# A change to a kernel

A Trainium2 kernel in raw Bass. Each change is traced through the code before it is run; then its result is given, and at the end why.

## The inputs

From the reference program:

~~~python
D_MODEL = 1024
BATCH = 1
SEQ = 512
DEPTH = 1
GRID_W = 64
CTX_LEN = 256
RMS_EPS = 1e-6
D_MIX = 2 * D_MODEL
HEAD_DIM = 64
SSD_WIDTH = D_MIX // 2
SSD_HEADS = SSD_WIDTH // HEAD_DIM
SSD_GROUPS = 4
SSD_HPG = SSD_HEADS // SSD_GROUPS
SSD_STATE = 128
SSD_CONV = 5
SSD_CHUNK = 128
SSD_CONV_DIM = SSD_WIDTH + 2 * SSD_GROUPS * SSD_STATE
HY_WIDTH = D_MIX - SSD_WIDTH
HY_HEADS = HY_WIDTH // HEAD_DIM
HY_ORDER = 2
HY_SHORT = 3
HY_EMB = 33
HY_BANDS = (HY_EMB - 1) // 2
HY_HIDDEN = 64
HY_TARGET = 1e-2
HY_FAST_DECAY = 0.3
HY_SLOW_DECAY = 1.5
HY_MAX_DECAY = math.log(HY_TARGET) / HY_FAST_DECAY
HY_MIN_DECAY = math.log(HY_TARGET) / HY_SLOW_DECAY
PEER_HEADS = 8
PEER_KEYS = 128
PEER_EXPERTS = PEER_KEYS * PEER_KEYS
PEER_TOPK = 16
PEER_DKEY = 256
PEER_BLOCK = 128
OFF_XBC = SSD_WIDTH
OFF_DT = OFF_XBC + SSD_CONV_DIM
OFF_HY = OFF_DT + 2 * SSD_HEADS
D_IN_PROJ = OFF_HY + (HY_ORDER + 1) * HY_WIDTH
DEPTH_2 = 2
N_EVEN = (DEPTH_2 + 1) // 2
N_ODD = DEPTH_2 // 2
def setup_inputs(seed=0):
    out = dict(first_inputs(seed))
    for name, value in second_inputs(seed + 1).items():
        if name != "x":
            out[name + "_2"] = value
    return out
def setup_inputs(seed=0):
    import zlib
    import numpy as np
    out = dict(_drawn_inputs(seed))
    spreads = {}
    factors = {'ssd_d': 2.803}
    for name, (base, spread) in spreads.items():
        noise = np.random.default_rng([zlib.crc32(name.encode()), seed]).standard_normal(out[name].shape)
        drawn = base * np.exp(spread * noise) if base else spread * noise
        out[name] = jnp.asarray(drawn.astype(out[name].dtype))
    for name, factor in factors.items():
        out[name] = (out[name] * factor).astype(out[name].dtype)
    return out
~~~

## The kernel

This version passes the check below. Parts that the changes do not touch are left out, as marked.

~~~python
import concourse.bass as bass
from concourse import mybir
# ... lines 3 to 8 stand in the diff
AX = mybir.AxisListType
class Queues:
    def __init__(self, nc, ctx):
        self.nc, self.ctx = nc, ctx
# ... lines 13 to 15 left out
        self.pend = {e: {} for e in self.q}
        for e in ("tensor", "vector", "scalar", "gpsimd"):
            self.sem(e)
    def sem(self, name):
        if name not in self.sems:
            self.sems[name] = self.ctx.enter_context(self.nc.semaphore("s_" + name))
            self.count[name] = 0
        return self.sems[name]
    def _waits(self, eng, deps):
        want = dict(self.pend[eng])
        self.pend[eng] = {}
# ... lines 27 to 35 left out
        for s, v in want.items():
            if v > self.seen[eng].get(s, 0):
                self.seen[eng][s] = v
                self.q[eng].append(("w", self.sems[s], v))
    def op(self, eng, fn, deps, inc=True):
# ... lines 41 to 45 left out
        self.q[eng].append(("o", fn, self.sems[eng], 1))
# ... lines 47 to 53 left out
    def P(self, fn, *deps, inc=True):
        return self.op("tensor", fn, deps, inc)
    def D(self, out, in_, name, *deps, eng="sync"):
        self.sem(name)
        self._waits(eng, deps)
        self.count[name] += 16
        self.q[eng].append(("o", lambda e: e.dma_start(out, in_), self.sems[name], 16))
        return (name, self.count[name])
    def barrier(self, *engines):
        for e in engines or ("tensor", "vector", "scalar", "gpsimd"):
            for s in ("tensor", "vector", "scalar", "gpsimd"):
                if self.count[s]:
                    self.pend[e][s] = self.count[s]
    def emit(self):
# ... lines 68 to 77 left out
        block.vector(lambda e: run(e, self.q["vector"]))
# ... lines 79 to 85 stand in the diff
    ("sinf", 2), ("hy_fb", 16), ("hy_norm", 8), ("norm2", 8), ("final_norm", 8), ("ln_g", 48), ("ln_b", 48),
# ... lines 87 to 93 left out
    at, out = 0, {}
# ... lines 95 to 99 left out
CST, NCST = layout(CST_COLS)
# ... lines 101 to 113 left out
class Program:
    def __init__(self, nc, T, stages, dumps=None):
        self.nc, self.T, self.stages, self.dumps = nc, T, stages, dumps
# ... lines 117 to 127 stand in the diff
        at, m = CST[name]
        return self.v(self.cst0 + at + k, m if n is None else n)
    def bank(self):
        b = self.nb
        self.nb = (self.nb + 1) % 8
        assert not self.busy[b], "bank in use"
        self.busy[b] = True
        return b
# ... lines 136 to 164 stand in the diff
        if op1 is None:
# ... lines 166 to 169 left out
    def cp(self, out, a, *deps, eng="vector"):
        return self.Q.op(eng, lambda e: e.tensor_copy(out, a), deps)
    def act(self, out, a, f, *deps, bias=0.0, scale=1.0):
        return self.Q.A(lambda e: e.activation(out, a, f, bias=bias, scale=scale), *deps)
# ... lines 174 to 179 left out
    def dump(self, name, ap, *deps):
        if self.dumps is not None:
            self.Q.barrier("gpsimd")
            o = self.nc.dram_tensor("dump_" + name, tuple(ap.shape), F32, kind="ExternalOutput").ap()
            t = self.Q.D(o, ap, "dump", deps, eng="gpsimd")
            for e in ("vector", "scalar", "tensor", "sync"):
                self.Q.pend[e]["dump"] = t[1]
            self.outtok = t
            self.dumps.append("dump_" + name)
    def begin(self):
# ... lines 190 to 213 stand in the diff
        t = self.ts(out, self.PS[b][:, 0:n], scale, ALU.mult, eps, ALU.add, deps)
# ... lines 215 to 217 left out
    def sumsq(self, srcs, n, sq, lhs, deps):
        b = self.bank()
        used = [None, None]
        for k, s in enumerate(srcs):
            q = self.v(sq + 512 * (k % 2), n)
# ... lines 223 to 229 stand in the diff
            b = self.bank()
            for k in range(nt):
                t = self.mm(self.PS[b][:, 0:n], ones, srcs[k], k == 0, k == nt - 1, deps[k], self.free[b])
            nd = [self.stt(dsts[k], self.PS[b][:, 0:n], -1.0 / (128 * nt), srcs[k], ALU.mult, ALU.add, t) for k in range(nt)]
            self.done(b, nd[-1])
            srcs, deps = dsts, nd
        b, t = self.sumsq(srcs, n, wk, ones, deps)
        r = self.v(wk + 1024, n)
        t = self.rstd(b, n, 1.0 / (128 * nt), eps, r, t)
        out = []
        for k in range(nt):
# ... lines 241 to 246 stand in the diff
        t = self.act(e, x, ACT.Abs, deps)
# ... lines 248 to 259 left out
    def modulation(self):
        sc = self.al(16)
# ... lines 262 to 271 stand in the diff
        self.done(b, t)
        for i, (a, nm) in enumerate(((8, "norm1"), (56, "norm1"), (32, "norm2"))):
            self.stt(self.v(self.COL + 8 * i, 8), self.v(self.MOD + a, 8), 1.0, self.prm(nm, 0, 8), ALU.add, ALU.mult, t)
        self.Q.barrier()
    def col(self, i, k):
        return self.v(self.COL + 8 * i + k, 1)
    def mod(self, m, k):
# ... lines 279 to 290 stand in the diff
        WDT = self.al(256)
        XNC = WKB
        xc = CHB
# ... lines 294 to 310 stand in the diff
                t = self.mm(PS[b][:, 32 * tt:32 * tt + 32], xnt(k, tt), self.v(WDT + 32 * k, 32), k == 0, k == 7, tw, self.free[b])
# ... lines 312 to 317 left out
        ta = self.act(self.v(S1, 32), self.prm("a_log", 0, 32), ACT.Exp, t)
        ta = self.ts(self.v(S1, 32), self.v(S1, 32), -1.0, ALU.mult, None, None, ta)
# ... lines 320 to 339 left out
        for o in range(16):
            ctx_too = o < 12
# ... lines 342 to 348 stand in the diff
            self.done(bs[0], t)
# ... lines 350 to 372 left out
        self.Q.barrier()
# ... lines 374 to 382 left out
        for d, order in ((0, (4, 5, 0, 1, 2)), (1, (5, 4, 3, 2, 1))):
# ... lines 384 to 413 left out
        self.Q.barrier("gpsimd", "vector")
# ... lines 415 to 420 left out
        self.Q.barrier()
# ... lines 422 to 425 left out
        for o in range(8):
# ... lines 427 to 470 left out
            ty = self.stt(y, y, self.prm("ssd_d", o), PS[by][:, :], ALU.mult, ALU.add, ty)
# ... lines 472 to 484 stand in the diff
                y = self.v(CHX + 512 * o, 512)
# ... lines 486 to 491 left out
            for o in (2 * g, 2 * g + 1):
                y = self.v(CHX + 512 * o, 512)
                t1 = self.stt(y, y, self.prm("ssd_norm", o), r, ALU.mult, ALU.mult, t)
# ... lines 495 to 502 stand in the diff
# ... lines 503 to 512 left out
    def shortconv(self, o, dst, wk, wst, deps=()):
        i = self.sc
        self.sc = (self.sc + 1) % 2
        b = self.bank()
        tok = self.group([self.PS[b][:, :]], [self.xn], 8, self.free[b])
        p = wk + 514 * i
        t = self.act(self.v(p + 1, 512), self.PS[b][:, :], ACT.Copy, tok, wst[i])
        self.done(b, t)
        t = self.ts(dst, self.v(p, 512), self.prm("hy_sw", o), ALU.mult, self.prm("hy_sb", o), ALU.add, t, deps)
        for j in (1, 2):
            t = self.stt(dst, self.v(p + j, 512), self.prm("hy_sw", 24 * j + o), dst, ALU.mult, ALU.add, t)
        wst[i] = t
        return t
    def sine(self, x, k, f, *deps):
# ... lines 527 to 529 left out
        for part in (6.28125, 0.0019350051879882812, 3.0199159819567e-07):
# ... lines 531 to 551 stand in the diff
        h = self.A[0:64, H2:H2 + 512]
# ... lines 553 to 555 left out
        for i, (w, r) in enumerate(((self.A[0:33, W12:W12 + 64], self.A[0:33, ZP:ZP + 512]),
# ... lines 557 to 560 left out
# ... lines 561 to 575 stand in the diff
            for half in range(2):
                self.Q.barrier("scalar")
# ... lines 578 to 599 left out
                for f in range(4):
# ... lines 601 to 621 left out
# ... lines 622 to 628 stand in the diff
                            tm = self.mm(PS[b][:, :], self.v(YF + 2048 * j + 512 * f + 128 * cc, 128),
                                         self.v(TB + 4096 + 2048 * j + 512 * f, 512), f == 0 and j == 0, f == 3 and j == 1, t4, self.free[b])
# ... lines 631 to 640 stand in the diff
                t = self.cp(hp.rearrange("p (r w) -> p r w", r=8), h.rearrange("p (w r) -> p r w", r=8), wkw)
                th = self.cp(h, hp, t, wh)
                wkw = [wkw, th]
                self.Q.barrier("tensor")
# ... lines 645 to 647 left out
        SQ, R = HF, HF + 1024
        self.Q.barrier()
        self.Q.barrier("sync")
        wr = [None, None]
        for o in range(8):
            vv = self.v(VC + 512 * o, 512)
            r = self.v(R + 512 * (o % 2), 512)
            b, t = self.sumsq([vv], 512, SQ, self.cst("bd64"), tv[o])
            t = self.rstd(b, 512, 1.0 / 64, 1e-6, r, t, wr[o % 2])
# ... lines 657 to 665 stand in the diff
        self.dump("h1", self.v(self.HX, 4096))
        self.top = self.base
    def totok4(self, SRC, DST, o, t):
        b = self.bank()
        for c in range(4):
            t1 = self.tr(self.PS[b][:, 128 * c:128 * c + 128], self.v(SRC + 512 * o + 128 * c, 128), t, self.free[b])
        d3 = self.v(DST, 4096).rearrange("p (c x) -> p c x", c=4)
        self.ut = self.cp(d3[:, :, 128 * o:128 * o + 128], self.PS[b][:, :].rearrange("p (c x) -> p c x", c=4), t1)
        self.done(b, self.ut)
# ... lines 675 to 691 stand in the diff
            tok = self.group([PS[b][:, :]], [hn], 8, nt, self.free[b])
# ... lines 693 to 695 left out
        Q.barrier("vector")
# ... lines 697 to 701 left out
        for tt in range(4):
# ... lines 703 to 758 left out
        Q.barrier()
        Q.barrier("sync")
        self.dump("et", self.v(ET, 1536))
        self.top = mark
# ... lines 763 to 765 left out
        wab, wst, tgw = [None] * 16, [None, None], []
        for t0 in range(0, 512, 4):
# ... lines 768 to 780 left out
            if t0 % 64 == 60:
# ... lines 782 to 815 stand in the diff
                    else:
                        t = self.tt(o, o, PS[b][:, :], ALU.add, tok, to[m])
                    if p == 0 and m == 0:
                        to = [None] * 8
                    to[m] = t
                    self.done(b, t)
                wv[p % 2] = tok
# ... lines 823 to 837 stand in the diff
            b = self.bank()
            tok = self.group([self.PS[b][:, :]], [src], K, deps, self.free[b])
            t = self.stt(self.H(o), self.PS[b][:, :], factor / self.ALPHA, self.H(o), ALU.mult, ALU.add, tok)
# ... lines 841 to 870 stand in the diff
        t = self.ts(dst, self.v(p, 512), self.prm(w, o), ALU.mult, self.prm(bias, o), ALU.add, t, deps)
        for j in (1, 2, 3):
            t = self.stt(dst, self.v(p + j, 512), self.prm(w, nw * j + o), dst, ALU.mult, ALU.add, t)
        wst[i] = t
# ... lines 875 to 880 stand in the diff
        tw = Q.D(self.v(RGW, 1024), T["rgw"], "rgw", eng="sync")
        tw2 = Q.D(self.v(WIF, 64), T["w_if"], "rgw", eng="sync")
        mark = self.top
        U, R, I_, GX = self.al(2048), self.al(2048), self.al(2048), self.al(2048)
        self.sc = 0
        z = [self.ms(self.v(PW + 515 * i, 3), 0.0) for i in range(2)]
        wst = [z, z]
# ... lines 888 to 891 left out
        tu = [self.conv4(self.v(U + 512 * o, 512), PW, wst, "rg_cw", 4, o, "rg_cb") for o in range(4)]
# ... lines 893 to 899 stand in the diff
        for g, dst, bias in ((0, R, "rg_ba"), (1, I_, "rg_bx")):
# ... lines 901 to 922 left out
        Q.barrier()
        self.top = mark
        QK, VT, SO, G4, GBC, EM = self.al(4096), self.al(2048), self.al(2048), self.al(4096), self.al(1024), self.al(1024)
        DW = self.al(2048)
        BC = SM + 16
# ... lines 928 to 957 left out
# ... lines 958 to 964 stand in the diff
            for c in range(4):
                t1 = self.tr(PS[b][:, 128 * c:128 * c + 128], self.v(VC + 512 * o + 128 * c, 128), t, self.free[b])
            tv = self.cp(self.v(VT, 2048).rearrange("p (c x) -> p c x", c=4)[:, :, 128 * o:128 * o + 128],
                         PS[b][:, :].rearrange("p (c x) -> p c x", c=4), t1)
# ... lines 969 to 975 stand in the diff
        wgb, wem, wdw, n = [None, None], [None, None], [tv] * 4, 0
        ty = []
        for h in range(4):
# ... lines 979 to 988 left out
            for j in range(4):
                N = 512 - 128 * j
# ... lines 991 to 1015 left out
            ty.append(t)
# ... lines 1017 to 1024 stand in the diff
        wr = [after, after]
# ... lines 1026 to 1039 left out
    def shifted(self, o, dst, wk, wst, mu):
# ... lines 1041 to 1047 stand in the diff
        t = self.tt(dst, self.v(p, 512), self.v(p + 1, 512), ALU.subtract, t)
        t = self.stt(dst, dst, mu, self.v(p + 1, 512), ALU.mult, ALU.add, t)
        wst[i] = t
        return t
    def tok4(self, src, dst, nt, o, deps, eng="vector"):
# ... lines 1053 to 1060 left out
    def odd(self):
        Q, PS, T = self.Q, self.PS, self.T
        YM = self.al(4096)
        WK, PW, PC = self.al(1536), self.al(1026), self.al(32)
# ... lines 1065 to 1067 left out
        R, K, KK = self.al(2048), self.al(2048), self.al(2048)
        AR, AT, BT, KT, VT = self.al(4096), self.al(2048), self.al(2048), self.al(2048), self.al(2048)
        mark = self.top
        V, LW, AV, CU = self.al(2048), self.al(2048), self.al(2048), self.al(2048)
        E1 = YM
# ... lines 1073 to 1078 stand in the diff
            t3.append(self.shifted(o, self.v(d, 512), PW, wst, self.prm("rk_mu", o)))
# ... lines 1080 to 1097 left out
        wr = [None, None]
# ... lines 1099 to 1133 left out
        for c in range(4):
# ... lines 1135 to 1141 left out
                         PS[b][:, :].rearrange("p (c x) -> p c x", c=4), ACT.Copy, t)
# ... lines 1143 to 1149 stand in the diff
            buf = bufs[sl]
            MQ, NQ, XT, X, Z, L, AU = (buf + a for a in (0, 1024, 2048, 2560, 3072, 3584, 4096))
# ... lines 1152 to 1248 left out
        Q.barrier()
        S = bufs[0]
# ... lines 1251 to 1263 left out
        ty = []
# ... lines 1265 to 1281 left out
            self.done(b, t1)
# ... lines 1283 to 1288 stand in the diff
        tw = Q.D(self.A[0:16, GB:GB + 256], T["gla_gB"], "gla", eng="scalar")
# ... lines 1290 to 1292 left out
        for at, n, f in proj:
# ... lines 1294 to 1300 stand in the diff
# ... lines 1301 to 1364 left out
        ty = []
# ... lines 1366 to 1379 left out
# ... lines 1380 to 1387 stand in the diff
    p = Program(nc, T, stages, dumps)
    with p.ctx:
# ... lines 1390 to 1394 left out
        if "inj" in T:
# ... lines 1396 to 1414 stand in the diff
        p.Q._waits("sync", [t])
        p.Q.emit()
def blocks(w):
    K, N = w.shape
    a = w.reshape(K // 128, 128, N // 128, 128).transpose(2, 0, 1, 3)
    return units(a.reshape(-1, 128, 128))
# ... lines 1421 to 1444 left out
        parts = [c, s, c.T / 512, s.T / 512]
        dft.append(np.concatenate([x.reshape(4, 128, 512).transpose(1, 0, 2).reshape(128, 2048) for x in parts], 1))
# ... lines 1447 to 1454 left out
def lay_out(I):
    I = {k: np.asarray(v) for k, v in I.items()}
# ... lines 1457 to 1459 left out
    P = {
        "c": cols(I["c"]), "cctx": cols(I["c_ctx"]), "b_mod": cols(I["b_mod"]), "norm1": cols(I["norm1"]),
        "ssd_cw": cols(I["ssd_conv_w"]), "ssd_cb": cols(I["ssd_conv_b"]), "a_log": row(I["ssd_a_log"]),
        "dt_bias": row(I["ssd_dt_bias"]), "ssd_d": cols(np.repeat(I["ssd_d"].reshape(-1), 64)),
        "ssd_norm": cols(I["ssd_norm"]), "hy_sw": cols(I["hy_short_w"]), "hy_sb": cols(I["hy_short_b"]),
        "hy_b1": pad(I["hy_b1"]), "hy_b2": pad(I["hy_b2"]),
# ... lines 1466 to 1476 left out
    prm = np.concatenate([P[n] for n, _ in PRM_COLS], 1)
# ... lines 1478 to 1480 left out
# ... lines 1481 to 1487 stand in the diff
# ... lines 1488 to 1519 left out
    T = {n: nc.dram_tensor(f"in_{n}", a.shape, F32, kind="ExternalInput").ap() for n, a in arrays.items()}
# ... lines 1521 to 1524 left out
~~~

## The check

Each version is built for the chip and then run in the instruction-level simulator with its race detector on. The run must end, and the outputs must be finite and agree with the reference within bounds. A version can fail by a data race, a semaphore race, a deadlock, NaN or inf, wrong values, a read of memory that it has not written, or a refusal by the build. The simulator fills memory that was never written with NaN and refuses most reads of bytes that still belong to an earlier tile.

## Change 1, to the kernel above

~~~diff
--- before.py
+++ after.py
@@ -3,6 +3,7 @@
 from contextlib import ExitStack
 import numpy as np
 F32 = mybir.dt.float32
+F32R = mybir.dt.float32r
 U32 = mybir.dt.uint32
 ALU = mybir.AluOpType
 ACT = mybir.ActivationFunctionType
@@ -79,7 +80,8 @@
         block.scalar(lambda e: run(e, self.q["scalar"]))
         block.gpsimd(lambda e: run(e, self.q["gpsimd"]))
         block.sync(lambda e: run(e, self.q["sync"]))
-RING = 6
+RS, RW = 3, 3
+RAW = ("w_mod",)
 PRM_COLS = [
     ("c", 8), ("cctx", 8), ("b_mod", 48), ("norm1", 8), ("ssd_cw", 80), ("ssd_cb", 16), ("a_log", 32),
     ("dt_bias", 32), ("ssd_d", 8), ("ssd_norm", 8), ("hy_sw", 72), ("hy_sb", 24), ("hy_b1", 1), ("hy_b2", 1),
@@ -117,11 +119,19 @@
         self.ctx = ExitStack()
     def al(self, n):
         at = self.top
-        self.top += n
+        self.top += (n + 7) // 8 * 8
         assert self.top <= self.size, (self.top, self.size)
         return at
     def v(self, at, n):
         return self.A[:, at:at + n]
+    def window(self, at, n):
+        if (at, n) not in self.windows:
+            self.windows[at, n] = self.nc.alloc_sbuf_tensor_at(f"R{at}_{n}", [128, n], F32R, offset=self.at0 + 4 * at)
+        self.live = [w for w in self.live if w[0] + w[1] <= at or w[0] >= at + n] + [(at, n)]
+        return self.windows[at, n][:, :]
+    def vr(self, at, n):
+        a, m = next(w for w in self.live if w[0] <= at and at + n <= w[0] + w[1])
+        return self.windows[a, m][:, at - a:at - a + n]
     def prm(self, name, k=0, n=1):
         return self.v(self.prm0 + PRM[name][0] + k, n)
     def cst(self, name, k=0, n=None):
@@ -136,29 +146,53 @@
     def done(self, b, *toks):
         self.busy[b] = False
         self.free[b] = list(toks)
-    def blk(self):
-        u, j = divmod(self.cur, 8)
-        self.cur += 1
-        return self.v(self.ring0 + 1024 * (u % RING) + 128 * j, 128), self.loaded[u], u, j == 7
-    def load_unit(self, u, *deps):
+    def load_unit(self, u):
         if u < len(self.units):
             name, i = self.units[u]
-            s = u % RING
-            self.loaded[u] = self.Q.D(self.v(self.ring0 + 1024 * s, 1024), self.T[name][i], f"ring{s}", *deps)
+            s = u % RS
+            self.loaded[u] = self.Q.D(self.v(self.st0 + 1024 * s, 1024), self.T[name][i], f"st{s}", self.st_free.get(u - RS))
+    def split_units(self, upto):
+        while self.next_split <= upto and self.next_split in self.loaded:
+            u = self.next_split
+            self.next_split += 1
+            if self.units[u][0] in RAW:
+                continue
+            st, wr = self.st0 + 1024 * (u % RS), self.wr0 + 2048 * (u % RW)
+            t = self.split(self.v(st, 1024), wr, wr + 1024, 1024, self.loaded[u], self.wr_free.get(u - RW))
+            self.splitted[u] = t
+            self.st_free[u] = t
+            self.load_unit(u + RS)
+    def split(self, src, hi, lo, n, *deps, hi_eng="scalar", lo_eng="vector"):
+        h, l = self.window(hi, n), self.window(lo, n)
+        hv = h.bitcast(F32)
+        t = self.act(h, src, ACT.Copy, deps) if hi_eng == "scalar" else self.cp(h, src, deps, eng=hi_eng)
+        return self.tt(l, src, hv, ALU.subtract, t, eng=lo_eng)
+    def released(self, u, tok):
+        self.wr_free[u] = tok
+        if self.units[u][0] in RAW:
+            self.st_free[u] = tok
+            self.load_unit(u + RS)
+        self.split_units(u + RW)
     def mm(self, out, lhsT, rhs, start, stop, *deps, inc=None):
         return self.Q.P(lambda e: e.matmul(out, lhsT, rhs, start=start, stop=stop), *deps,
                         inc=stop if inc is None else inc)
     def group(self, outs, rhss, K, *deps):
         tok = None
         for k in range(K):
-            w, loaded, u, last = self.blk()
+            u, j = divmod(self.cur, 8)
+            self.cur += 1
+            at = self.wr0 + 2048 * (u % RW) + 128 * j
+            hi, lo = self.vr(at, 128), self.vr(at + 1024, 128)
             for i, (o, r) in enumerate(zip(outs, rhss)):
-                fin = i == len(outs) - 1
-                tok = self.mm(o, w, r(k), k == 0, k == K - 1, loaded, deps,
-                              inc=fin and (k == K - 1 or last))
-            if last:
-                self.load_unit(u + RING, tok)
+                xh, xl = r(k)
+                self.mm(o, hi, xh, k == 0, False, self.splitted[u], deps, inc=False)
+                self.mm(o, hi, xl, False, False, inc=False)
+                tok = self.mm(o, lo, xh, False, k == K - 1, inc=i == len(outs) - 1 and (k == K - 1 or j == 7))
+            if j == 7:
+                self.released(u, tok)
         return tok
+    def pair(self, at, nt, w=512):
+        return lambda k: (self.vr(at + w * k, w), self.vr(at + w * (nt + k), w))
     def tt(self, out, a, b, op, *deps, eng="vector"):
         return self.Q.op(eng, lambda e: e.tensor_tensor(out, a, b, op), deps)
     def ts(self, out, a, s1, op0, s2=None, op1=None, *deps, eng="vector"):
@@ -190,24 +224,31 @@
         nc, ctx = self.nc, self.ctx
         self.Q = Queues(nc, ctx)
         self.size = 53100
-        self.A = ctx.enter_context(nc.sbuf_tensor("A", [128, self.size], F32))
+        self.at0 = (nc.sbuf_base + 63) // 64 * 64
+        self.A = nc.alloc_sbuf_tensor_at("A", [128, self.size], F32, offset=self.at0)
+        self.windows, self.live = {}, []
         self.PS = [ctx.enter_context(nc.psum_tensor(f"ps{i}", [128, 512], F32)) for i in range(8)]
         self.top, self.nb, self.busy, self.free = 0, 0, [False] * 8, [[] for _ in range(8)]
-        self.ring0 = self.al(1024 * RING)
+        self.st0 = self.al(1024 * RS)
+        self.wr0 = self.al(2048 * RW)
         self.prm0 = self.al(NPRM)
         self.cst0 = self.al(NCST)
         self.units = [(n, i + j) for n, i, m in stream_order(self.stages) for j in range(m)]
-        self.loaded, self.cur = {}, 0
+        self.loaded, self.cur, self.next_split = {}, 0, 0
+        self.st_free, self.wr_free, self.splitted = {}, {}, {}
         self.tp = self.Q.D(self.v(self.prm0, NPRM), self.T["prm"], "prm", eng="scalar")
         self.tc = self.Q.D(self.v(self.cst0, NCST), self.T["cst"], "cst", eng="scalar")
-        for u in range(RING):
+        for u in range(RS):
             self.load_unit(u)
+        self.split_units(RW - 1)
         for e in ("vector", "scalar", "tensor", "gpsimd"):
             self.Q.pend[e].update({"prm": 16, "cst": 16})
         self.MOD = self.al(96)
         self.COL = self.al(64)
         self.HX = self.al(4096)
         self.base = self.top
+        self.HR = self.base
+        self.HODD = self.base + 17960
     def H(self, k):
         return self.v(self.HX + 512 * k, 512)
     def rstd(self, b, n, scale, eps, out, *deps):
@@ -223,7 +264,7 @@
             t = self.act(q, s, ACT.Square, used[k % 2], deps[k] if isinstance(deps, list) and len(deps) == len(srcs) else deps)
             used[k % 2] = self.mm(self.PS[b][:, 0:n], lhs, q, k == 0, k == len(srcs) - 1, t, self.free[b], inc=True)
         return b, used[(len(srcs) - 1) % 2]
-    def norm(self, srcs, dsts, n, gains, shifts, eps, wk, deps, mean=False):
+    def norm(self, srcs, dsts, n, gains, shifts, eps, wk, deps, mean=False, parts=None):
         ones = self.cst("ones")
         nt = len(srcs)
         if mean:
@@ -241,6 +282,9 @@
             u = self.stt(dsts[k], srcs[k], gains[k], r, ALU.mult, ALU.mult, t)
             if shifts is not None:
                 u = self.act(dsts[k], dsts[k], ACT.Identity, u, bias=shifts[k])
+            if parts is not None:
+                u = [u, self.split(dsts[k], parts + n * k, parts + n * (nt + k), n, u,
+                                   lo_eng="gpsimd" if k % 2 else "vector")]
             out.append(u)
         return out
     def softplus(self, x, e, w, p, *deps):
@@ -262,10 +306,24 @@
         pc = self.prm("c", 0, 16).rearrange("p (a k) -> p k a", a=2)
         s = self.v(sc, 16).rearrange("p (k a) -> p k a", a=2)
         t = self.act(s, pc, ACT.Silu)
+        ROW = self.al(6144)
+        tr = []
+        for n in range(12):
+            b = self.bank()
+            for k in range(8):
+                u, j = divmod(self.cur, 8)
+                self.cur += 4
+                w = self.v(self.st0 + 1024 * (u % RS) + 128 * j, 512)
+                tok = self.mm(self.PS[b][0:2, :], self.v(sc + 2 * k, 2), w, k == 0, k == 7, self.loaded[u], t, self.free[b], inc=True)
+                if j == 4:
+                    self.released(u, tok)
+            tr.append(self.cp(self.A[0:2, ROW + 512 * n:ROW + 512 * n + 512], self.PS[b][0:2, :], tok))
+            self.done(b, tr[-1])
         b = self.bank()
         ps = self.PS[b]
         for o in range(48):
-            tok = self.group([ps[:, 2 * o:2 * o + 2]], [lambda k: self.v(sc + 2 * k, 2)], 8, t, self.free[b])
+            tok = self.Q.P(lambda e, o=o: e.transpose(ps[:, 2 * o:2 * o + 2], self.A[0:2, ROW + 128 * o:ROW + 128 * o + 128],
+                                                      self.A[0:2, self.cst0:self.cst0 + 2]), tr, self.free[b])
         m3 = self.v(self.MOD, 96).rearrange("p (a o) -> p o a", a=2)
         t = self.tt(m3, ps[:, 0:96].rearrange("p (o a) -> p o a", a=2),
                     self.prm("b_mod", 0, 48).unsqueeze(2).to_broadcast([128, 48, 2]), ALU.add, tok)
@@ -279,12 +337,14 @@
         return self.v(self.MOD + 8 * m + k, 1)
     def first(self):
         Q, PS, T = self.Q, self.PS, self.T
+        top = self.top
         self.modulation()
-        XN = self.al(4096)
+        self.top = top
         CHX = self.al(4096)
         mark = self.top
         CHB, CHC = self.al(3072), self.al(2048)
         XTOK, BTOK, XDF, HS = self.al(6144), self.al(3072), self.al(4096), self.al(8192)
+        XN = HS
         WKB = self.al(2048)
         WK = self.HX
         DT, AA, AC, DTE, ET, DW, S1, S2, S3 = (self.al(192) for _ in range(9))
@@ -294,17 +354,23 @@
         tx = Q.D(self.v(self.HX, 4096).rearrange("p (k t) -> p k t", k=8), T["xT"].rearrange("(k p) t -> p k t", p=128), "x", eng="scalar")
         tcx = Q.D(self.v(xc, 2048).rearrange("p (k t) -> p k t", k=8), T["ctxT"].rearrange("(k p) t -> p k t", p=128), "x2", eng="scalar")
         tw = Q.D(self.v(WDT, 256), T["w_dt"], "wdt", eng="scalar")
-        nt = self.norm([self.H(k) for k in range(8)], [self.v(XN + 512 * k, 512) for k in range(8)], 512,
-                       [self.col(0, k) for k in range(8)], [self.mod(0, k) for k in range(8)], 1e-6, XTOK, [tx] * 8)
-        ntc = self.norm([self.v(xc + 256 * k, 256) for k in range(8)], [self.v(XNC + 256 * k, 256) for k in range(8)], 256,
+        nt = self.norm([self.H(k) for k in range(8)], [self.v(CHX + 512 * k, 512) for k in range(8)], 512,
+                       [self.col(0, k) for k in range(8)], [self.mod(0, k) for k in range(8)], 1e-6, XTOK, [tx] * 8, parts=XN)
+        ntc = self.norm([self.v(xc + 256 * k, 256) for k in range(8)], [self.v(BTOK + 256 * k, 256) for k in range(8)], 256,
                         [self.col(1, k) for k in range(8)], [self.v(self.MOD + 48 + k, 1) for k in range(8)], 1e-6, XTOK + 1536, [tcx] * 8)
+        for k in range(8):
+            self.split(self.v(BTOK + 256 * k, 256), WKB + 256 * k, XDF + 2048 + 256 * k, 256, ntc[k])
         self.Q.barrier()
-        self.dump("xn", self.v(XN, 4096))
-        def xn(k):
-            return self.v(XN + 512 * k, 512)
-        self.xn = xn
+        self.dump("xn", self.v(CHX, 4096))
+        xnd = self.nc.dram_tensor("normed", (128, 4096), F32, kind="Internal").ap()
+        txs = Q.D(xnd, self.v(CHX, 4096), "xns", nt)
+        for e in ("scalar", "vector"):
+            Q.pend[e]["xns"] = 16
+        self.xn = self.pair(XN, 8)
+        def xnc(k):
+            return self.vr(WKB + 256 * k, 256), self.vr(XDF + 2048 + 256 * k, 256)
         def xnt(k, tt):
-            return self.v(XN + 512 * k + 128 * tt, 128) if tt < 4 else self.v(XNC + 256 * k + 128 * (tt - 4), 128)
+            return self.v(CHX + 512 * k + 128 * tt, 128) if tt < 4 else self.v(BTOK + 256 * k + 128 * (tt - 4), 128)
         b = self.bank()
         for tt in range(6):
             for k in range(8):
@@ -342,7 +408,7 @@
             i = o % 2
             bs = [self.bank()] + ([self.bank()] if ctx_too else [])
             outs = [PS[bs[0]][:, 0:512]] + ([PS[bs[1]][:, 0:256]] if ctx_too else [])
-            rh = [xn, lambda k: self.v(XNC + 256 * k, 256)][:len(bs)]
+            rh = [self.xn, xnc][:len(bs)]
             tok = self.group(outs, rh, 8, self.free[bs[0]], self.free[bs[-1]])
             pb, ab = PB + 776 * i, AB + 772 * i
             t = self.act(self.v(pb + 2, 512), PS[bs[0]][:, 0:512], ACT.Copy, tok, wpb[i])
@@ -472,13 +538,19 @@
             self.done(by, ty)
         self.Q.barrier()
         self.dump("y", self.v(CHX, 4096))
+        self.top = mark
+        XN = self.al(8192)
+        self.xn = self.pair(XN, 8)
+        XR = self.al(4096)
+        tx = Q.D(self.v(XR, 4096), xnd, "xnr", txs, eng="scalar")
+        tn = [self.split(self.v(XR + 512 * k, 512), XN + 512 * k, XN + 4096 + 512 * k, 512, tx) for k in range(8)]
         ZW, SQ, R = WK, WK + 1024, WK + 2048
         wz, wr = [None] * 2, [None, None]
         for g in range(4):
             ty = []
             for o in (2 * g, 2 * g + 1):
                 b = self.bank()
-                tok = self.group([PS[b][:, :]], [xn], 8, self.free[b])
+                tok = self.group([PS[b][:, :]], [self.xn], 8, tn, self.free[b])
                 zz = self.v(ZW + 512 * (o % 2), 512)
                 t = self.act(zz, PS[b][:, :], ACT.Silu, tok, wz[o % 2])
                 self.done(b, t)
@@ -495,8 +567,8 @@
             wr[g % 2] = t1
         self.Q.barrier()
         self.dump("ossd", self.v(CHX, 4096))
-        self.top = mark
-        self.hyena(CHX)
+        self.top = mark + 8192
+        self.hyena(CHX, mark)
     def to_tok(self, o, dl, dc, t, XTOK, BTOK):
         dst, w, at = (XTOK, 1024, 128 * o) if o < 8 else (BTOK, 512, 128 * (o - 8))
         b, b2 = self.bank(), self.bank()
@@ -531,21 +603,44 @@
             t = self.stt(x, k, -part, x, ALU.mult, ALU.add, t)
         t = self.ts(x, x, 3.1415925, ALU.min, -3.1415925, ALU.max, t)
         return self.act(x, x, ACT.Sin, t)
-    def hyena(self, OS):
+    def hyena(self, OS, low):
         Q, PS, T = self.Q, self.PS, self.T
         VC = self.al(4096)
         UT = self.al(4096)
-        mark = self.top
-        TB = self.al(8192)
-        HF = self.al(4096)
-        YF = self.al(4096)
-        KW = self.al(2048)
         WK = self.al(1028)
-        DEC, W3 = self.HX, self.HX + 2048
-        H2, XO, W12, ZP = self.al(512), self.al(1024), self.al(128), KW
+        XP = self.al(2048)
         self.sc = 0
         z = [self.ms(self.v(WK + 514 * i + a, 1), 0.0) for i in range(2) for a in (0, 513)]
         wst = [z, z]
+        xd = self.nc.dram_tensor("factors", (16, 128, 512), F32, kind="Internal").ap()
+        tv, tfac, wxp = [], [], [None] * 4
+        for o in range(24):
+            if o < 8:
+                tv.append(self.shortconv(o, self.v(VC + 512 * o, 512), WK, wst))
+                if o:
+                    self.totok4(VC, UT, o - 1, tv[o - 1])
+                continue
+            if o == 8:
+                self.totok4(VC, UT, 7, tv[7])
+            at = self.v(XP + 512 * (o % 4), 512)
+            t = self.shortconv(o, at, WK, wst, wxp[o % 4])
+            wxp[o % 4] = Q.D(xd[o - 8], at, f"xp{o % 4}", t, eng="gpsimd")
+            tfac.append(wxp[o % 4])
+        self.dump("vc", self.v(VC, 4096))
+        Q.barrier()
+        for e in ("scalar", "gpsimd"):
+            for i in range(4):
+                Q.pend[e][f"xp{i}"] = 64
+        keep = self.top
+        self.top = low
+        HF = self.al(4096)
+        YF = self.al(4096)
+        assert self.top <= keep
+        self.top = keep
+        TB = self.al(8192)
+        KW = self.al(2048)
+        DEC, W3 = self.HX, self.HX + 2048
+        H2, XO, W12, ZP = self.al(512), XP, self.al(128), KW
         tz = [Q.D(self.A[0:33, ZP:ZP + 512], T["zpos"], "hz", eng="scalar"),
               Q.D(self.A[0:33, W12:W12 + 64], T["hy_w1"], "hz", eng="scalar"),
               Q.D(self.A[0:64, W12 + 64:W12 + 128], T["hy_w2"], "hz", eng="scalar")]
@@ -561,15 +656,8 @@
             self.done(b, t)
             t = self.sine(h, kk, P64("sinf", i), t)
         th = t
-        tv = []
-        for o in range(8):
-            tv.append(self.shortconv(o, self.v(VC + 512 * o, 512), WK, wst))
-            if o:
-                self.totok4(VC, UT, o - 1, tv[o - 1])
-        self.totok4(VC, UT, 7, tv[7])
         wh = wy = wkw = None
-        self.dump("vc", self.v(VC, 4096))
-        wtb = []
+        wxo = [None] * 4
         for order in range(2):
             self.Q.barrier("scalar")
             tt = Q.D(self.v(TB, 8192), T["dft"][order], "dft", eng="scalar")
@@ -622,7 +710,7 @@
                     wkw = [t4, td2]
                 for cc in range(4):
                     o = 4 * half + cc
-                    tx1 = self.shortconv(8 * (order + 1) + o, self.v(XO + 512 * (cc % 2), 512), WK, wst)
+                    tx1 = Q.D(self.v(XO + 512 * cc, 512), xd[8 * order + o], f"xo{cc}", tfac, wxo[cc], eng="gpsimd")
                     b = self.bank()
                     for f in range(4):
                         for j in range(2):
@@ -631,10 +719,8 @@
                     vv = self.v(VC + 512 * o, 512)
                     t = self.stt(vv, vv, self.prm("hy_fb", 8 * order + o), PS[b][:, :], ALU.mult, ALU.add, tm)
                     self.done(b, t)
-                    t = self.tt(vv, vv, self.v(XO + 512 * (cc % 2), 512), ALU.mult, t, tx1)
-                    tv[o] = t
-                    if order == 0 and half == 1:
-                        pass
+                    t = self.tt(vv, vv, self.v(XO + 512 * cc, 512), ALU.mult, t, tx1)
+                    tv[o] = wxo[cc] = t
                 wy = tm
             if order == 0:
                 hp = self.A[0:64, KW:KW + 512]
@@ -657,9 +743,14 @@
             wr[o % 2] = self.stt(vv, vv, self.prm("hy_norm", o), r, ALU.mult, ALU.mult, t)
         tx = Q.D(self.v(self.HX, 4096).rearrange("p (k t) -> p k t", k=8), T["xT"].rearrange("(k p) t -> p k t", p=128), "x", eng="sync")
         src = [OS + 512 * k for k in range(8)] + [VC + 512 * k for k in range(8)]
+        assert TB + 8192 <= self.size
+        Q.barrier()
+        self.top = UT
+        OP = self.al(16384)
+        to = [self.split(self.v(src[k], 512), OP + 512 * k, OP + 8192 + 512 * k, 512, lo_eng="gpsimd" if k % 2 else "vector") for k in range(16)]
         for o in range(8):
             b = self.bank()
-            tok = self.group([PS[b][:, :]], [lambda k: self.v(src[k], 512)], 16, wr, self.free[b])
+            tok = self.group([PS[b][:, :]], [self.pair(OP, 16)], 16, to, self.free[b])
             t = self.stt(self.H(o), PS[b][:, :], self.mod(2, o), self.H(o), ALU.mult, ALU.add, tok, tx)
             self.done(b, t)
         self.Q.barrier()
@@ -675,17 +766,18 @@
         return self.ut
     def peer(self):
         Q, PS, T = self.Q, self.PS, self.T
-        HN = self.al(4096)
+        HN = self.HR
+        self.top = HN + 8192
+        dense = self.top
         ET = self.al(1536)
         mark = self.top
         QT, SK, SC, S2, CA, CB = self.al(8192), self.al(256), self.al(2048), self.al(2048), self.al(2048), self.al(2048)
         V16, I16, IF, SV, CI, CJ, EG, M8 = (self.al(256) for _ in range(8))
         WK = SC
         ts = Q.D(self.v(SK, 256), T["subk"], "subk", eng="scalar")
-        nt = self.norm([self.H(k) for k in range(8)], [self.v(HN + 512 * k, 512) for k in range(8)], 512,
-                       [self.col(2, k) for k in range(8)], [self.mod(3, k) for k in range(8)], 1e-6, WK, [None] * 8)
-        def hn(k):
-            return self.v(HN + 512 * k, 512)
+        nt = self.norm([self.H(k) for k in range(8)], [self.v(CA + 512 * k, 512) for k in range(8)], 512,
+                       [self.col(2, k) for k in range(8)], [self.mod(3, k) for k in range(8)], 1e-6, WK, [None] * 8, parts=HN)
+        hn = self.pair(HN, 8)
         tq = []
         for o in range(16):
             b = self.bank()
@@ -782,34 +874,42 @@
                 t = Q.D(gd[tg], self.v(STG + 8192 * (tg % 2), 8192), f"gw{tg % 2}", t)
                 wst[tg % 2] = t
                 tgw.append(t)
-        self.top = mark
-        OUT, GB, AC = self.al(4096), self.al(8192), self.al(8192)
+        self.top = dense
+        OUT, TM, GB, AC = self.al(4096), self.al(1024), self.al(6144), self.al(16384)
         Q.barrier("sync", "scalar", "vector", "tensor")
         gv = gd.rearrange("g i x -> i g x")
-        def load_g(g, *deps):
-            return Q.D(self.v(GB + 4096 * (g % 2), 4096).rearrange("p (g x) -> p g x", g=8), gv[:, :, 512 * g:512 * g + 512],
-                       f"gr{g % 2}", *deps)
-        wg = [load_g(0, tgw), load_g(1)]
-        ta, wv = {}, [None, None]
+        wg, rg = {}, {}
+        def load_g(n):
+            if n < 32:
+                wg[n] = Q.D(self.v(GB + 2048 * (n % 3), 2048).rearrange("p (g x) -> p g x", g=8), gv[:, :, 256 * n:256 * n + 256],
+                            f"gr{n % 3}", tgw, rg.get(n - 3))
+        for n in range(3):
+            load_g(n)
+        ta, wv, wtm = {}, [None, None], [None, None]
         for g in range(17):
             if g < 16:
-                gb = self.v(GB + 4096 * (g % 2), 4096).rearrange("p (g j t) -> p g j t", g=8, j=8)
                 ta[g] = []
                 for j in range(8):
+                    n, jj = 2 * g + j // 4, j % 4
+                    if jj == 2 and n:
+                        load_g(n + 2)
+                    gb = self.v(GB + 2048 * (n % 3), 2048).rearrange("p (g j t) -> p g j t", g=8, j=4)
                     b = self.bank()
                     tok = self.group([PS[b][:, :]], [hn], 8, self.free[b])
-                    ac = self.v(AC + 4096 * (g % 2) + 512 * j, 512)
-                    t = self.act(ac, PS[b][:, :], ACT.Gelu, tok, wv[g % 2], tgw if g == 0 else None)
+                    ac = self.v(TM + 512 * (j % 2), 512)
+                    t = self.act(ac, PS[b][:, :], ACT.Gelu, tok, wtm[j % 2], tgw if g == 0 else None)
                     self.done(b, t)
                     a3 = ac.rearrange("p (g t) -> p g t", g=8)
-                    ta[g].append(self.tt(a3, a3, gb[:, :, j, :], ALU.mult, t, wg[g % 2]))
-                if g + 2 < 16:
-                    wg[g % 2] = load_g(g + 2, ta[g][-1])
+                    t = rg[n] = self.tt(a3, a3, gb[:, :, jj, :], ALU.mult, t, wg[n])
+                    at = AC + 8192 * (g % 2) + 512 * j
+                    wtm[j % 2] = self.split(ac, at, at + 4096, 512, t, wv[g % 2], tgw if g == 0 else None,
+                                            lo_eng="gpsimd")
+                    ta[g].append(wtm[j % 2])
             if g:
                 p = g - 1
                 for m in range(8):
                     b = self.bank()
-                    tok = self.group([PS[b][:, :]], [lambda j: self.v(AC + 4096 * (p % 2) + 512 * j, 512)], 8, ta[p], self.free[b])
+                    tok = self.group([PS[b][:, :]], [self.pair(AC + 8192 * (p % 2), 8)], 8, ta[p], self.free[b])
                     o = self.v(OUT + 512 * m, 512)
                     if p == 0:
                         t = self.cp(o, PS[b][:, :], tok)
@@ -823,15 +923,18 @@
         self.dump("pe", self.v(OUT, 4096))
         tr = [self.stt(self.H(k), self.v(OUT + 512 * k, 512), self.mod(5, k), self.H(k), ALU.mult, ALU.add, to[k]) for k in range(8)]
         self.norm([self.H(k) for k in range(8)], [self.H(k) for k in range(8)], 512,
-                  [self.prm("final_norm", k) for k in range(8)], None, 1e-6, AC, tr)
+                  [self.prm("final_norm", k) for k in range(8)], None, 1e-6, AC, tr, parts=self.HR)
         Q.barrier()
         self.dump("x1", self.v(self.HX, 4096))
         self.top = self.base
     ALPHA = 4.0 ** 0.25
-    def ln(self, i, wk, deps):
+    def ln(self, i, wk, deps, parts):
         return self.norm([self.H(k) for k in range(8)], [self.H(k) for k in range(8)], 512,
                          [self.prm("ln_g", 8 * i + k) for k in range(8)], [self.prm("ln_b", 8 * i + k) for k in range(8)],
-                         1e-5 / self.ALPHA ** 2, wk, deps, mean=True)
+                         1e-5 / self.ALPHA ** 2, wk, deps, mean=True, parts=parts)
+    def split_tiles(self, src, at, nt, *deps):
+        return [self.split(self.v(src + 512 * k, 512), at + 512 * k, at + 512 * (nt + k), 512, deps,
+                           lo_eng="gpsimd" if k % 2 else "vector") for k in range(nt)]
     def add_back(self, src, K, factor, *deps):
         out = []
         for o in range(8):
@@ -841,30 +944,35 @@
             self.done(b, t)
             out.append(t)
         return out
-    def ffn(self, i):
+    def ffn(self, i, parts):
         PS = self.PS
-        HB = self.al(22 * 512)
+        self.top = self.HR + 8192
+        HB = self.al(22 * 1024)
         WK = self.al(1536)
+        TM = self.al(1024)
+        hr = self.pair(self.HR, 8)
         th = []
+        wtm = [None, None]
         for f in range(22):
             bg, bu = self.bank(), self.bank()
-            tg = self.group([PS[bg][:, :]], [self.H], 8, self.free[bg])
-            hb = self.v(HB + 512 * f, 512)
-            t = self.act(hb, PS[bg][:, :], ACT.Silu, tg)
+            tg = self.group([PS[bg][:, :]], [hr], 8, self.free[bg])
+            hb = self.v(TM + 512 * (f % 2), 512)
+            t = self.act(hb, PS[bg][:, :], ACT.Silu, tg, wtm[f % 2])
             self.done(bg, t)
-            tu = self.group([PS[bu][:, :]], [self.H], 8, self.free[bu])
+            tu = self.group([PS[bu][:, :]], [hr], 8, self.free[bu])
             t = self.tt(hb, hb, PS[bu][:, :], ALU.mult, t, tu)
             self.done(bu, t)
-            th.append(t)
-        t = self.add_back(lambda k: self.v(HB + 512 * k, 512), 22, 0.5, th)
-        self.ln(i, WK, t)
+            wtm[f % 2] = self.split(hb, HB + 512 * f, HB + 512 * (22 + f), 512, t, lo_eng="gpsimd")
+            th.append(wtm[f % 2])
+        t = self.add_back(self.pair(HB, 22), 22, 0.5, th)
+        self.ln(i, WK, t, parts)
         self.Q.barrier()
         self.top = self.base
     def conv4(self, dst, wk, wst, w, nw, o, bias, *deps):
         i = self.sc
         self.sc = (self.sc + 1) % 2
         b = self.bank()
-        tok = self.group([self.PS[b][:, :]], [self.H], 8, self.free[b])
+        tok = self.group([self.PS[b][:, :]], [self.pair(self.HR, 8)], 8, self.free[b])
         p = wk + 515 * i
         t = self.act(self.v(p + 3, 512), self.PS[b][:, :], ACT.Copy, tok, wst[i])
         self.done(b, t)
@@ -875,6 +983,8 @@
         return t
     def even(self):
         Q, PS, T = self.Q, self.PS, self.T
+        hr = self.pair(self.HR, 8)
+        self.top = self.HR + 8192
         YM = self.al(4096)
         WK, PW, SM = self.al(1536), self.al(1030), self.al(64)
         RGW, WIF = self.al(1024), self.al(64)
@@ -893,7 +1003,7 @@
         tg = []
         for o in range(4):
             b = self.bank()
-            tok = self.group([PS[b][:, :]], [self.H], 8, self.free[b])
+            tok = self.group([PS[b][:, :]], [hr], 8, self.free[b])
             t = self.act(self.v(GX + 512 * o, 512), PS[b][:, :], ACT.Gelu_apprx_tanh, tok)
             self.done(b, t)
         tg = t
@@ -958,7 +1068,7 @@
         VC = DW
         for o in range(4):
             b = self.bank()
-            tok = self.group([PS[b][:, :]], [self.H], 8, self.free[b])
+            tok = self.group([PS[b][:, :]], [hr], 8, self.free[b])
             t = self.act(self.v(VC + 512 * o, 512), PS[b][:, :], ACT.Copy, tok)
             self.done(b, t)
             b = self.bank()
@@ -969,7 +1079,7 @@
             self.done(b, tv)
         for o in range(4):
             b = self.bank()
-            tok = self.group([PS[b][:, :]], [self.H], 8, self.free[b])
+            tok = self.group([PS[b][:, :]], [hr], 8, self.free[b])
             tso = self.act(self.v(SO + 512 * o, 512), PS[b][:, :], ACT.Sigmoid, tok)
             self.done(b, tso)
         sc = float(128 ** -0.5)
@@ -1017,8 +1127,9 @@
         self.head_norm([YM + 2048 + 512 * h for h in range(4)], "ones", 128, 1e-6, "ml_norm", None, WK, DW, ty, after=wdw)
         t = self.tt(self.v(YM + 2048, 2048), self.v(YM + 2048, 2048), self.v(SO, 2048), ALU.mult, tso, self.hn_tok)
         self.dump("yml", self.v(YM + 2048, 2048))
-        t = self.add_back(lambda k: self.v(YM + 512 * k, 512), 8, 1.0, t)
-        self.ln(1, WK, t)
+        t = self.split_tiles(YM, QK, 8, t, ty)
+        t = self.add_back(self.pair(QK, 8), 8, 1.0, t)
+        self.ln(1, WK, t, self.HR)
         Q.barrier()
         self.top = self.base
     def head_norm(self, tiles, mat, n, eps, gain, shift, wk, r2, deps, after=None):
@@ -1041,7 +1152,7 @@
         i = self.sc
         self.sc = (self.sc + 1) % 2
         b = self.bank()
-        tok = self.group([self.PS[b][:, :]], [self.H], 8, self.free[b])
+        tok = self.group([self.PS[b][:, :]], [self.pair(self.HODD, 8)], 8, self.free[b])
         p = wk + 513 * i
         t = self.act(self.v(p + 1, 512), self.PS[b][:, :], ACT.Copy, tok, wst[i])
         self.done(b, t)
@@ -1073,6 +1184,9 @@
         self.sc = 0
         z = [self.ms(self.v(PW + 513 * i, 1), 0.0) for i in range(2)]
         wst = [z, z]
+        assert AT == self.HODD
+        hxd = self.nc.dram_tensor("waiting", (128, 4096), F32, kind="Internal").ap()
+        ths = Q.D(hxd, self.v(self.HX, 4096), "hxs", eng="gpsimd")
         t3 = []
         for o in range(12):
             d = (R, K, V)[o // 4] + 512 * (o % 4)
@@ -1143,7 +1257,9 @@
             self.done(b, t)
         Q.barrier()
         self.top = mark
-        WT, HH = self.al(2048), self.al(2048)
+        WT, HH = self.HX, self.HX + 2048
+        for e in ("vector", "scalar"):
+            Q.pend[e]["hxs"] = 16
         bufs = [self.al(4608) for _ in range(2)]
         wb = [None, None]
         def head(h, sl):
@@ -1283,6 +1399,12 @@
         self.dump("yrk", self.v(YM, 2048))
         Q.barrier()
         self.top = top0
+        for e in ("sync", "scalar"):
+            Q.barrier(e)
+        HR = self.al(8192)
+        hr = self.pair(HR, 8)
+        thx = Q.D(self.v(self.HX, 4096), hxd, "hxl", ths)
+        tsp = self.split_tiles(self.HX, HR, 8, thx)
         GQ, GK, BC, VC, SO = self.al(1024), self.al(1024), self.al(1024), self.al(2048), self.al(2048)
         KE, VT, KT, AT, KV, S = self.al(1024), self.al(2048), self.al(1024), self.al(2048), self.al(2048), self.al(2048)
         E1, E2, GB, WG, GD, DC = self.al(1024), self.al(1024), self.al(256), self.al(128), self.al(512), self.al(16)
@@ -1294,7 +1416,7 @@
             tp[at] = []
             for o in range(n):
                 b = self.bank()
-                tok = self.group([PS[b][:, :]], [self.H], 8, self.free[b])
+                tok = self.group([PS[b][:, :]], [hr], 8, tsp, self.free[b])
                 t = self.act(self.v(at + 512 * o, 512), PS[b][:, :], f, tok)
                 self.done(b, t)
                 tp[at].append(t)
@@ -1380,8 +1502,9 @@
         self.head_norm([YM + 2048 + 512 * h for h in range(4)], "ones", 128, 1e-5, "gla_norm", None, WK, E1, ty)
         t = self.tt(self.v(YM + 2048, 2048), self.v(YM + 2048, 2048), self.v(SO, 2048), ALU.mult, self.hn_tok)
         self.dump("ygla", self.v(YM + 2048, 2048))
-        t = self.add_back(lambda k: self.v(YM + 512 * k, 512), 8, 1.0, t)
-        self.ln(4, WK, t)
+        t = self.split_tiles(YM, HR, 8, t, ty)
+        t = self.add_back(self.pair(HR, 8), 8, 1.0, t)
+        self.ln(4, GQ, t, self.HR)
         Q.barrier()
         self.top = self.base
 def build(nc, T, stages, dumps=None):
@@ -1396,19 +1519,21 @@
             t = p.Q.D(p.v(p.HX, 4096).rearrange("p (k t) -> p k t", k=8), T["inj"].rearrange("(k p) t -> p k t", p=128), "inj")
             for e in ("vector", "scalar", "tensor", "gpsimd"):
                 p.Q.pend[e].update({"inj": 16})
+            p.split_tiles(p.HX, p.HR, 8, t)
+            p.Q.barrier()
         if "even" in stages:
-            p.ffn(0)
+            p.ffn(0, p.HR)
             p.dump("a0", p.v(p.HX, 4096))
             p.even()
             p.dump("b0", p.v(p.HX, 4096))
-            p.ffn(2)
+            p.ffn(2, p.HR)
             p.dump("c0", p.v(p.HX, 4096))
         if "odd" in stages:
-            p.ffn(3)
+            p.ffn(3, p.HODD)
             p.dump("a1", p.v(p.HX, 4096))
             p.odd()
             p.dump("b1", p.v(p.HX, 4096))
-            p.ffn(5)
+            p.ffn(5, None)
             p.dump("c1", p.v(p.HX, 4096))
         p.Q.barrier("sync")
         t = p.Q.D(T["out"].rearrange("(k p) t -> p k t", p=128), p.v(p.HX, 4096).rearrange("p (k t) -> p k t", k=8), "out")
@@ -1481,7 +1606,7 @@
     out = {
         "prm": np.ascontiguousarray(prm), "cst": cst, "dft": dft, "zpos": zpos, "decay": decay,
         "xT": np.ascontiguousarray(I["x"][0].T), "ctxT": np.ascontiguousarray(I["ctx"][0].T),
-        "w_mod": blocks(I["w_mod"][0]),
+        "w_mod": np.ascontiguousarray(I["w_mod"][0].reshape(4, 2, 128, 12, 512).transpose(3, 0, 2, 1, 4)).reshape(48, 128, 1024),
         "w_in": blocks(np.concatenate([w_in[:, 1024:3072], w_in[:, :1024], w_in[:, 3104:]], 1)),
         "w_dt": kp(w_in[:, 3072:3104]), "w_out": blocks(I["w_out"][0]),
         "hy_w1": I["hy_w1"][0], "hy_w2": I["hy_w2"][0], "hy_w3": I["hy_w3"][0],
~~~

### Trace

1. The hunks, in the diff's order.
   - F32R is named. RING becomes RS, RW = 3, 3, with RAW = ("w_mod",).
   - `al` rounds to 8 words. `window`/`vr` give F32R views over A.
   - The weight ring becomes raw slots (st0, semaphores st0..st2) plus split slots (wr0).
   - `group` issues three matmuls per block.
   - `begin` places A by offset and defines HR and HODD = base + 17960.
   - `norm` gains `parts`.
   - `modulation` multiplies with w_mod as the moving operand, then transposes.
   - `first` puts XN in HS, spills to DRAM `normed` and reloads it.
   - `hyena` stores factors in DRAM, and its buffers move.
   - `peer` takes three GB slots, TM and split AC. `ffn`, `even` and `odd` read split pairs, and `odd` spills HX.
   - `lay_out` reorders w_mod.

2. Does the two-stage ring run without a hole? Start: units 0, 1, 2 load into st slots 0, 1, 2, and `split_units(2)` skips them as RAW. Modulation has 12·8 half units with `self.cur += 4`, so u = 4n + k//2 and j is 0 or 4, ending at u = 47. At u = 45, `released` loads unit 48 into slot 0, and `split_units(48)` emits its split, waiting on `loaded[48]` and `wr_free[45]`. That split then issues `load_unit(51)`, waiting on the split. In steady state the release of u splits u+3, and u+3 was loaded when u was split. Every wait names an instruction emitted earlier, so no cycle forms.

3. Is the raw slot free when the split's token arrives? The token is that of the subtraction, which waits for the activation Copy, so both readers of the raw slot are done. The old split slot is released by the third matmul at j == 7, issued with `inc` true. By the Trainium skill's TensorE page, matmuls complete in program order, so the two uncounted ones before it are also done.

4. Does the w_mod layout match? `reshape(4, 2, 128, 12, 512).transpose(3, 0, 2, 1, 4)` gives unit 4n + kk, partition p, half h. K index 256·kk + 128·h + p is k = 2·kk + h, at column 512·h, which is 128·j for j = 0, 4. The output is [2, 512] fp32, one bank. Transposes of [2, 128] fill `ps[:, 2*o:2*o+2]` with a fastest, as the next rearrange reads. The identity is the first two columns of `cst0`; the CST table is not printed, so which constant is first stays unseen.

5. Are the operands legal? `window` tensors are F32R in SBUF, written by ScalarE, VectorE or GpSimd. GpSimd is used only as `lo_eng`, reading src and hi in SBUF, never PSUM. The moving width is 512 or 256, within one bank. Each group starts with `k == 0` on the hi·hi product and ends on lo·hi, so only one start clears the bank. hi·hi + hi·lo + lo·hi drops only lo·lo, which keeps the values near fp32.

6. `first`: `self.top = top` lays CHX and CHB over sc and ROW. Modulation ends in `Q.barrier()`, and the x, context and w_dt loads go on scalar, which carries that pending wait. XN = HS spans 8192 words, exactly hi and lo of eight 512-word tiles. The context pair sits at WKB and XDF+2048, 2048 words each, and its plain copy at BTOK. Where PB and AB lie is left out. `to_tok` overwrites BTOK only after transposes that follow the `xnt` matmuls on the tensor queue.

7. CHX is stored to `normed` by a DMA counted on xns, and scalar and vector must see 16 before any later write. The reload waits `txs` on scalar, after a full barrier. XN is then mark..mark+8192 and XR the next 4096. VC later covers XR, after the barrier that precedes `ossd`.

8. `hyena` factors: o = 8..23 is 16 tiles over four slots, four stores of 16 each, so 64 on each xp semaphore, as the pend says. Reloads wait for all of `tfac` and `wxo[cc]`, the previous multiply. HF and YF fill exactly the 8192 words of XN, after a barrier that covers its tensor reads. Could the sine scratch lie in XO and meet the GpSimd-queue load without an order? The lines that place `kk` are left out; no printed line shows that overlap. OP starts at UT = base+16384 and runs to base+32768, after `Q.barrier()`; VC and CHX are below it.

9. `peer` dense: n = 0, 1, 2 are loaded first. At n = 1, jj = 2, `load_g(3)` enters slot 0 and waits `rg[0]`, the last multiply of n = 0. At n = 31 `load_g(33)` is refused by `n < 32`; n = 30 likewise. TM slot j%2 waits on GpSimd's subtraction, which follows the scalar read. The AC half is 8192 words: hi 4096, lo 4096, as `pair(AC + 8192 * (p % 2), 8)` reads. For g = 2, `wv[0]` was set when p = 0 was multiplied. GpSimd is missing from the barrier before the loop, but its first AC write follows a scalar token, and scalar is in that barrier and waits `tgw`.

10. `even`: RGW is loaded on sync with no barrier, and now lies near base+14920, inside HB tiles 13 to 15. The last ffn unit's release, on the final matmul, queues a split and then `load_unit` on sync. That load waits the split, which waits the matmul. Sync therefore reaches RGW after HB's last read. The final split uses QK, VT and SO, 8192 contiguous words, after t, the multiply that reads SO.

11. `odd`: `assert AT == self.HODD` fixes the address. AT, BT, KT and VT are 8192 words, the size of the pair written by `ffn(3, p.HODD)`. That write lands on HB only after add_back's matmuls. HX is stored on the GpSimd queue after the ffn barrier. WT and HH reuse HX, with vector and scalar held to hxs = 16; whether GpSimd writes there is not printed. The reload on sync follows a sync barrier and `ths`. `self.ln(4, GQ, t, self.HR)` moves the scratch off WK, which the parts would overwrite; 1536 words fit GQ plus GK.

12. Space: ring words go from 6144 to 9216. Dense peer ends at base+35840, so base must be at most 17260. NPRM and NCST are not fully printed, so the total cannot be formed.

13. Weighing: no printed line gives a certain fault. The riskiest access is the unbarriered RGW load over HB, closed by the `load_unit` chained through the split in `released`. Unseen scratch placement in `hyena` and `first` leaves some risk of a race. The forecast is a pass.

Verdict before the run: it passes the check (chance of passing: 74 in 100).

### Result

The version passed the check.

## Why change 1 passed

A near version failed with a data race:

~~~text
RaceCondition: Single-core race (core 0)
READ(A_49) without proper synchronization with prior op WRITE(A_49) which is DVE instruction #3490, but this READ is only synchronized with DVE instructions through #3489. The current op is SDMA packets on HWDGE queue of SP (qSPDynamicHW) engines 0,1,2,3,4,5,6,7,8,9,10,11,12,13,14,15 (#665 on engine 0).
[cut]
~~~

From that version to this one:

~~~diff
--- before.py
+++ after.py
@@ -1187,5 +1187,5 @@
         assert AT == self.HODD
         hxd = self.nc.dram_tensor("waiting", (128, 4096), F32, kind="Internal").ap()
-        ths = Q.D(hxd, self.v(self.HX, 4096), "hxs")
+        ths = Q.D(hxd, self.v(self.HX, 4096), "hxs", eng="gpsimd")
         t3 = []
         for o in range(12):
~~~

The place where this could most easily have broken is the new spill of HX, `Q.D(hxd, self.v(self.HX, 4096), "hxs", eng="gpsimd")`. It names no dependency, so all its order comes from its queue.

`ffn` ends in `self.Q.barrier()`. With no arguments, that loops over `("tensor", "vector", "scalar", "gpsimd")` and fills `pend` for those four, not for sync. `_waits` turns `pend` into waits on that queue. On gpsimd the store therefore stands behind the vector and scalar counts that include the last writes of HX: in `ln`, the `stt` on vector and then the Identity activation on scalar that adds the shift. If an earlier GpSimd instruction already took those waits, they still stand ahead of the store on the same queue.

The near version left `eng` at its default `"sync"`. The message shows the read on the SP queue, synchronized through DVE #3489 while the write was #3490. Likely #3489 is the subtraction of the weight split emitted inside the last `group` of `add_back`; the following `load_unit` on sync waits for it. #3490 is then the next vector instruction, the `stt` into `self.H(o)`. The writes of `ln` come later still, equally unwaited on sync.

The deciding rule comes from the code: a default barrier holds four queues, and sync is not one of them. The message confirms it.

On a chip. No chip run of this version is shown, and a pass in the simulator leaves that open.

The trace in hindsight. Step 11 decided it, in one clause: "HX is stored on the GpSimd queue after the ffn barrier." It did not spell out that the barrier leaves sync out, which is what the near version's run shows. Step 13 instead called the RGW load on sync the riskiest access. That load is closed as step 10 says: the chain through the split reaches the matmul that reads HB, though not the later vector writes of HX.

The pass settles, for the checker, the doubts resting on left-out lines: the first CST table (step 4), PB and AB (step 6), the sine scratch (step 8), GpSimd writes to HX (step 11) and the space total (step 12).

To carry over. When a change adds a DMA with no explicit dependency after a barrier, check that the barrier's engine list includes the queue that issues the DMA; waits inherited from earlier DMAs on that queue may stop short of the last write to the source.
